# A change to a kernel

A Trainium2 kernel in raw Bass. Each change is traced through the code before it is run; then its result is given, and at the end why.

## The inputs

From the reference program:

~~~python
D_MODEL = 1024
BATCH = 1
SEQ = 512
DEPTH = 2
CONV_CH = D_MODEL // 2
CONV_WIDTH = 31
DIFF_HEADS = 4
DIFF_HEAD_DIM = (D_MODEL // 2) // DIFF_HEADS // 2
DIFF_QK = 2 * DIFF_HEADS * DIFF_HEAD_DIM
DIFF_V = DIFF_HEADS * 2 * DIFF_HEAD_DIM
ROPE_THETA = 500000.0
ROT_DIM = DIFF_HEAD_DIM // 4
GDN_HEADS = 4
GDN_HEAD_DIM = (D_MODEL // 2) // GDN_HEADS
GDN_W = GDN_HEADS * GDN_HEAD_DIM
GDN_CONV = 4
GDN_CHUNK = 64
FOX_HEADS = 4
FOX_HEAD_DIM = (D_MODEL // 2) // FOX_HEADS
FOX_W = FOX_HEADS * FOX_HEAD_DIM
Q_BLOCK = 128
D_FF = ((8 * D_MODEL + 3 * 256 - 1) // (3 * 256)) * 256
EVEN_IN = 2 * CONV_CH + 2 * DIFF_QK + DIFF_V
ODD_IN = 4 * GDN_W + 2 * GDN_HEADS + 3 * FOX_W + FOX_HEADS
MIX_W = CONV_CH + DIFF_V
kernel_name = 'hybrid_conformer_diffattn_gdn_fox'
~~~

The reference program's inputs, by name, type and shape:

~~~text
x: float32 [1, 512, 1024]
mix_norm_w: float32 [2, 1024]
ffn_norm_w: float32 [2, 1024]
final_norm_w: float32 [1024]
w_in_even: float32 [1, 1024, 2560]
conv_w: float32 [1, 31, 512]
conv_b: float32 [1, 512]
conv_ln_w: float32 [1, 512]
conv_ln_b: float32 [1, 512]
lambda_q1: float32 [1, 64]
lambda_k1: float32 [1, 64]
lambda_q2: float32 [1, 64]
lambda_k2: float32 [1, 64]
diff_subln_w: float32 [1, 128]
gdn_conv_w: float32 [1, 4, 1536]
w_in_odd: float32 [1, 1024, 3596]
gdn_a_log: float32 [1, 4]
gdn_dt_bias: float32 [1, 4]
gdn_norm_w: float32 [1, 128]
fox_forget_bias: float32 [1, 4]
w_out: float32 [2, 1024, 1024]
w_gate: float32 [2, 1024, 2816]
w_up: float32 [2, 1024, 2816]
w_down: float32 [2, 2816, 1024]
~~~

## The kernel

This version passes the check below. Parts that the changes do not touch are left out, as marked.

~~~python
import math
import numpy as np
import concourse.bass as bass
from concourse import mybir
P = 128
S = 512
D = 1024
NB = S // P
KD = D // P
FF = 2816
KF = FF // P
H = 4
TAPS, GTAPS = 31, 4
TILE = 1024
# ... lines 15 to 17 left out
T_GU0 = T_OUT0 + KD
T_DN0 = T_GU0 + 2 * KF
T_IN1 = T_DN0 + KF
T_OUT1 = T_IN1 + 29
T_GU1 = T_OUT1 + KD
T_DN1 = T_GU1 + 2 * KF
N_TILES = T_DN1 + KF
E_IN0 = 0
E_OUT0 = E_IN0 + 20
E_GU0 = E_OUT0 + KD
E_DN0 = E_GU0 + 2 * KF
E_IN1 = E_DN0 + KD
E_OUT1 = E_IN1 + 28
E_GU1 = E_OUT1 + KD
E_DN1 = E_GU1 + 2 * KF
HEAD_TILE = 4
RING = 4
# ... lines 35 to 41 stand in the diff
V_CONVB = V_CONVW + 4 * TAPS + 4
V_LNW = V_CONVB + 4
V_LNB = V_LNW + 4
V_SUBLN = V_LNB + 4
V_GCONV = V_SUBLN + 1
V_GNORM = V_GCONV + 12 * GTAPS
# ... lines 48 to 53 left out
GROUPS, SHIFTS, TAP_STEPS = 4, 4, 6
# ... lines 55 to 59 left out
UNROLLED = 28
# ... lines 61 to 78 left out
    return sum(len(gdn_made(engine, j)) for j in range(i % 2, i, 2)) + gdn_made(engine, i).index(name) + 1
# ... lines 80 to 91 left out
        kind = slot[0]
        last = SLOTS[n - 1] if n else ("q", 1)
        after = [[], [], [], []]
# ... lines 95 to 160 left out
def odd_streams():
# ... lines 162 to 169 left out
    gated = [item for a in range(NB) for item in (("gy", a), ("gy_lo", a))]
# ... lines 171 to 177 left out
def shape_constants():
# ... lines 179 to 189 left out
    const = np.concatenate(parts, axis=1).astype(np.float32)
    half = 8
    inv = (1.0 / (np.float32(500000.0) ** (np.arange(half, dtype=np.float32) / half))).astype(np.float32)
    ang = np.arange(S, dtype=np.float32)[:, None] * inv[None, :]
    cos, sin = np.cos(ang).astype(np.float32).T, np.sin(ang).astype(np.float32).T
    rc, rs, perm = np.ones((P, S)), np.zeros((P, S)), np.zeros((P, P))
    for p in range(P):
        q = p % 64
        if q < half:
            rc[p], rs[p], perm[p + half, p] = cos[q], -sin[q], 1.0
        elif q < 2 * half:
# ... lines 201 to 207 stand in the diff
    SC_FOX = float(DH) ** -0.5
    SC_DIFF = 0.125
    size = {f32: 4, f32r: 4, bf16: 2}
    def at(name, shape, dt, offset):
        t = nc.alloc_sbuf_tensor_at(name, [P] + list(shape), dt, offset=offset)
        return t, offset + (int(np.prod(shape)) * size[dt] + 31) // 32 * 32
    base = 16512
    xT, p = at("xT", [KD, S], f32, base)
    raw, p = at("raw", [RAW, TILE], f32, p)
    wring, p = at("wring", [RING, 2, TILE], f32r, p)
    at_H = p
    HH, p = at("HH", [KD, 2, S], f32r, p)
    consts, p = at("consts", [5 + len(LEVELS), P], f32, p)
    at_work = p
    hbuf, p = at("hbuf", [2, S], f32, p)
    sqb, p = at("sqb", [2, S], f32, p)
    squares, _ = at("squares", [4, S], f32, at_work)
    ssq, p = at("ssq", [S], f32, p)
# ... lines 226 to 228 left out
    at_A = p = (p + 2848 - at_H % 256 + 255) // 256 * 256 + at_H % 256
    AA, p = at("AA", [KF, 2, S], f32r, p)
    gbuf, p = at("gbuf", [2, S], f32, p)
    ubuf, p = at("ubuf", [2, S], f32, p)
# ... lines 233 to 236 left out
    rtok, q = at("rtok", [NB], f32, q)
    nst, q = at("nst", [NB], f32, q)
    lam, q = at("lam", [8], f32, q)
    lst, q = at("lst", [8], f32, q)
# ... lines 241 to 243 left out
    ost, q = at("ost", [2, 16], f32, q)
# ... lines 245 to 263 left out
    rope, q = at("rope", [2 * S + P], f32, q)
# ... lines 265 to 269 left out
    first_raw, _ = at("first_raw", [FIRST - RAW, TILE], f32, q)
# ... lines 271 to 280 left out
    cw, _ = at("cw", [4 * GROUPS * TAP_STEPS, 32], f32, at_A + 4 * 2 * S * 4)
# ... lines 282 to 291 left out
    y_low, _ = at("y_low", [H, S], f32r, at_M)
    y_high, _ = at("y_high", [H, S], f32r, at_M + H * S * 4)
# ... lines 294 to 296 left out
    fbuf, _ = at("fbuf", [2, S], f32, at_z)
    FT, _ = at("FT", [2, NB, P], f32, at_z + 2 * S * 4)
    zT, q = at("zT", [H, S], f32, q)
    last_fox, _ = at("last_fox", [2, S], f32r, q)
# ... lines 301 to 304 left out
    cin, _ = at("cin", [S + GTAPS - 1], f32, at_A)
    hrow, _ = at("hrow", [S], f32, at_z)
    rows, q = at("rows", [H, P], f32r, at_A + 3 * 2 * S * 4)
    pairs, q = at("pairs", [2, 4 * NB * H], f32r, q)
    pick, q = at("pick", [16], f32r, q)
    assert q <= at_A + 4 * 2 * S * 4
    q = at_A + 4 * 2 * S * 4
    G8, q = at("G8", [8, H, P], f32, q)
    assert q == at_M
# ... lines 314 to 320 stand in the diff
    lmask = {b: consts[:, 5 + n].bitcast(i32) for n, b in enumerate(LEVELS)}
    def over_heads(ap):
        return ap.unsqueeze(1).broadcast_to([P, H, P])
    def per_head(ap):
        return ap.unsqueeze(2).broadcast_to([P, H, P])
    def blk(b):
        return slice(b * P, (b + 1) * P)
# ... lines 328 to 331 left out
    def vcol(n):
        return vec[:, n:n + 1]
# ... lines 334 to 338 left out
    def sem(name):
        if name not in sems:
            sems[name] = nc.alloc_semaphore(name)
        return sems[name]
    def slot_round(t):
        return t // RING + 1
    def raw_count(t):
        return 16 * (t // RAW + 1 if t < RAW else t // RAW)
# ... lines 347 to 352 left out
    first_loaded = [sem(f"first_loaded{n}") for n in range(FIRST - RAW)]
    gdn_mm, gdn_act, gdn_dve, gdn_pool = [[sem(f"gdn{n}_{e}") for n in range(2)] for e in ("products", "act", "dve", "pool")]
    const_loaded, vec_loaded, rope_loaded, small_loaded = map(sem, ("const_loaded", "vec_loaded", "rope_loaded", "small_loaded"))
    raw_loaded = [sem(f"raw_loaded{n}") for n in range(RAW)]
    hi_ready = [sem(f"hi_ready{n}") for n in range(RING)]
    lo_ready = [sem(f"lo_ready{n}") for n in range(RING)]
    tile_used, evacuated = sem("tile_used"), sem("evacuated")
    feed_hi, feed_sq, ssq_done, h_ready = map(sem, ("feed_hi", "feed_sq", "ssq_done", "h_ready"))
    norm_sum, norm_ms, norm_sqrt, norm_tok, norm_bc, norm_rstd = map(
        sem, ("norm_sum", "norm_ms", "norm_sqrt", "norm_tok", "norm_bc", "norm_rstd"))
    y_ready = sem("y_ready")
    down_done = sem("down_done")
    out_done = sem("out_done")
    dchain = sem("dve_chain")
    UNITS = [(h, i) for h in range(H) for i in range(NB)]
    FINAL = 4
# ... lines 369 to 379 left out
    def _(sp):
        def load_x(part):
            n0, n1 = X_PART.index(part), KD - X_PART[::-1].index(part)
            sp.dma_start(xT[:, n0:n1], x_d[:, n0:n1]).then_inc(x_loaded[part], 16)
        sp.dma_start(vec[:], vec_d).then_inc(vec_loaded, 16)
        load_x(0)
        sp.dma_start(raw[:, 0, 0:S], w_d[0][:, 0:S]).then_inc(sem("half_loaded"), 16)
        load_x(1)
        sp.dma_start(raw[:, 0, S:TILE], w_d[0][:, S:TILE]).then_inc(raw_loaded[0], 16)
        load_x(2)
        sp.dma_start(raw[:, 1], w_d[1]).then_inc(raw_loaded[1], 16)
        load_x(3)
        sp.dma_start(first_raw[:, 0], w_d[2]).then_inc(first_loaded[0], 16)
        load_x(4)
        sp.dma_start(first_raw[:, 1], w_d[3]).then_inc(first_loaded[1], 16)
        sp.dma_start(consts[:, 0:3].rearrange("p a b -> p (a b)"), const_d[:, 0:3 * P]).then_inc(const_loaded, 16)
        sp.dma_start(rowv[0:1, :], row_d).then_inc(small_loaded, 16)
        def replicate(c):
            sp.wait_ge(sem("gated"), c + 1)
            if c == 2:
                sp.wait_ge(sem("conv_mm"), 1)
            elif c == 3:
                sp.wait_ge(tile_used, T_OUT0)
            dst = replicas[c]
            for sh in range(SHIFTS):
                for g in range(GROUPS if c < 2 else GROUPS // 2):
                    sp.dma_start(dst[32 * sh:32 * sh + 32, g], ub[c % 2][32 * g:32 * g + 32, sh:sh + REP]).then_inc(sem(f"replicated{c}"), 16)
        for t in range(FIRST, UNROLLED):
            sp.wait_ge(hi_ready[raw_before(t) % RING], slot_round(raw_before(t)))
            sp.wait_ge(lo_ready[raw_before(t) % RING], slot_round(raw_before(t)))
            sp.dma_start(raw[:, t % RAW], w_d[t]).then_inc(raw_loaded[t % RAW], 16)
            if t == FIRST + RAW - 1:
                sp.dma_start(rope[:], rope_d).then_inc(rope_loaded, 16)
# ... lines 413 to 419 stand in the diff
                sp.wait_ge(hi_ready[behind], done)
# ... lines 421 to 434 stand in the diff
        def lo(t):
            pool.wait_ge(hi_ready[t % RING], slot_round(t))
            if t >= RING:
                pool.wait_ge(tile_used, t - RING + 1)
            nc.gpsimd.tensor_tensor(wring[:, t % RING, 1], raw[:, t % RAW], wring[:, t % RING, 0].bitcast(f32),
                                    ALU.subtract).then_inc(lo_ready[t % RING], 1)
# ... lines 441 to 443 left out
        pool.wait_ge(evacuated, E_IN1)
        nc.gpsimd.memset(cin[:, 0:GTAPS - 1], 0.0).then_inc(sem("cin_zero"), 1)
        pool.wait_ge(sem("gdn_scalars"), 1)
        for kind, a in odd_order():
# ... lines 448 to 456 left out
    def _(act):
        def hi(t):
            if RAW <= t < FIRST:
                act.wait_ge(first_loaded[t - RAW], 16)
            else:
                act.wait_ge(raw_loaded[t % RAW], raw_count(t))
            if t >= RING:
                act.wait_ge(tile_used, t - RING + 1)
            nc.scalar.activation(wring[:, t % RING, 0], raw_tile(t), ACT.Copy).then_inc(hi_ready[t % RING], 1)
# ... lines 466 to 501 stand in the diff
                for j in range(RING):
                    t = td + RING + j
                    act.wait_ge(raw_loaded[t % RAW], r * (16 * RING // RAW) + raw_count(t))
                    act.wait_ge(tile_used, r * RING + (t - RING + 1))
                    nc.scalar.activation(wring[:, t % RING, 0], raw[:, t % RAW], ACT.Copy).then_inc(hi_ready[t % RING], 1)
            for t in range(td + RING + whole * RING, td + KF + (0 if last else RING - LATE)):
                hi(t)
        act.wait_ge(sem("warm_zero"), 1)
        nc.scalar.activation(z8[:].rearrange("p a b -> p (a b)"), rstd[:, 0:8 * NB], ACT.Copy).then_inc(sem("warm_act"), 1)
        act.wait_ge(vec_loaded, 16)
        for n in range(KD):
            act.wait_ge(x_loaded[X_PART[n]], 16)
            feed_hi_(0, n)
            if n < 2:
                act.wait_ge(raw_loaded[0] if n else sem("half_loaded"), 16)
                ins = nc.scalar.activation(wring[:, 0, 0, n * S:(n + 1) * S], raw[:, 0, n * S:(n + 1) * S], ACT.Copy)
                ins.then_inc(hi_ready[0] if n else sem("first_hi"), 1)
# ... lines 519 to 523 left out
        def diff_exp(u):
            n = (u % NB + 1) * P
            for m in range(2):
# ... lines 527 to 529 left out
                nc.scalar.activation(pbuf[:, u % 2, m, 0:n], PS[:, 4 + 2 * (u % 2) + m, 0:n], ACT.Exp,
                                     bias=amax[:, u % 2, m:m + 1],
                                     accum_out=asum[:, u % 2, m:m + 1]).then_inc(sem("diff_exp"), 1)
        def weights_copy(u):
# ... lines 534 to 537 left out
            nc.scalar.activation(WT[:, u % 2, 0:i + 1], PS[:, DIFF_T, 0:(i + 1) * P].rearrange("p (j c) -> p j c", c=P),
                                 ACT.Copy).then_inc(sem("diff_wt"), 1)
        for kind, a in even_order():
            if kind == "qk" and a == (0, 0):
                act.wait_ge(sem("masks_loaded"), 16)
                nc.scalar.activation(mask16[:, 0], ident, ACT.Copy).then_inc(sem("mask16"), 1)
                nc.scalar.activation(mask16[:, 1], cmask, ACT.Copy).then_inc(sem("mask16"), 1)
# ... lines 545 to 560 left out
                act.wait_ge(sem("gated"), a + 1)
# ... lines 562 to 572 left out
            elif kind == "diff_v":
# ... lines 574 to 576 left out
                nc.scalar.activation(osq[:], PS[:, DIFF_V, 0:P], ACT.Square,
                                     accum_out=ost[:, 0, a:a + 1]).then_inc(sem("diff_osq"), 1)
# ... lines 579 to 584 left out
            elif kind == "conv_silu":
                act.wait_ge(sem("ln_scaled"), a + 1)
                nc.scalar.activation(ytmp[:, a], cacc[:, a], ACT.Silu, bias=vcol(V_LNB + a),
                                     scale=vcol(V_LNW + a)).then_inc(sem("y_tmp"), 1)
# ... lines 589 to 660 left out
        def gdn(i, k):
# ... lines 662 to 665 left out
            def product(step):
                act.wait_ge(gdn_mm[st], gdn_count("pe", i, step))
# ... lines 668 to 691 left out
            elif k == STEP_N:
                act.wait_ge(gdn_dve[st], gdn_count("dve", i, "ms"))
                nc.scalar.activation(ost[:, 0, 4 * i:4 * i + 4], ost[:, 0, 4 * i:4 * i + 4], ACT.Sqrt).then_inc(made, 1)
            elif k == STEP_B:
                product(k)
                nc.scalar.activation(qT[:, :, blk(i)], hd(Y), ACT.Copy, scale=vcol(V_GNORM)).then_inc(made, 1)
        def fox_columns(u):
            return (u % NB + 1) * P
        def fox_exp(u):
            n = fox_columns(u)
            act.wait_ge(sem("fox_max"), u + 1)
            nc.scalar.activation(fbuf[:, u % 2, 0:n], PS[:, u % 2, 0:n], ACT.Exp, bias=amax[:, 0, u % 2:u % 2 + 1],
                                 accum_out=asum[:, 0, u % 2:u % 2 + 1]).then_inc(sem("fox_exp"), 1)
        def fox_copy(u):
            n = fox_columns(u)
            act.wait_ge(sem("fox_t"), u + 1)
            nc.scalar.activation(FT[:, u % 2].rearrange("p j c -> p (j c)")[:, 0:n], PS[:, u % 2, 0:n], ACT.Copy).then_inc(sem("fox_wt"), 1)
        def fox_high(u):
            h, i = UNITS[u]
            act.wait_ge(sem("fox_pv"), u + 1)
            nc.scalar.activation(fox_out(h, 0)[:, blk(i)], PS[:, u % 2, 0:P], ACT.Copy).then_inc(sem("fox_hi"), 1)
        for kind, a in odd_order():
# ... lines 714 to 719 left out
            elif kind == "z_silu":
                act.wait_ge(evacuated, E_IN1 + 24 + a + 1)
                nc.scalar.activation(zT[:, a], zT[:, a], ACT.Silu).then_inc(sem("z_silu"), 1)
# ... lines 723 to 728 left out
            elif kind == "gy":
                act.wait_ge(sem("gy_ready"), a + 1)
                nc.scalar.activation(y_high[:, :, blk(a)], qT[:, :, blk(a)], ACT.Copy).then_inc(sem("y_hi"), 1)
        for n in range(KD):
            if n < 4:
                hi(T_OUT1 + RING + n)
            feed(3, n, E_OUT1)
            if n >= 4:
# ... lines 737 to 745 stand in the diff
        seq = [0]
        def link(ins):
            seq[0] += 1
            ins.then_inc(dchain, 1)
            dve.wait_ge(dchain, seq[0])
        def feed_lo(s, n):
            dve.wait_ge(feed_hi, KD * s + n + 1)
            V.scalar_tensor_tensor(HH[:, n, 1], xT[:, n], vcol(V_NORM + KD * s + n), HH[:, n, 0].bitcast(f32),
                                   ALU.mult, ALU.subtract).then_inc(h_ready, 1)
        def add_square(s, n):
            if n == 0:
                return
            dve.wait_ge(feed_sq, KD * s + n + 1)
            if n == 1:
                if s:
                    dve.wait_ge(norm_sum, s)
                V.tensor_tensor(ssq[:], squares[:, 0], squares[:, 1], ALU.add).then_inc(ssq_done, 1)
            else:
                dve.wait_ge(ssq_done, 7 * s + n - 1)
                V.tensor_tensor(ssq[:], ssq[:], squares[:, n % 4], ALU.add).then_inc(ssq_done, 1)
        def norm_rstd_tokens(s, sums):
            dve.wait_ge(norm_sum, s + 1)
            V.tensor_scalar(nst[:], sums, 1.0 / D, 1e-6, ALU.mult, ALU.add).then_inc(norm_ms, 1)
            dve.wait_ge(norm_sqrt, s + 1)
            V.reciprocal(rtok[:], nst[:]).then_inc(norm_tok, 1)
        def norm_copy(s, bank):
            dve.wait_ge(norm_bc, s + 1)
# ... lines 773 to 779 left out
        def residual(n, e, bank):
            V.tensor_tensor(xT[:, n], xT[:, n], PS[:, bank], ALU.add).then_inc(evacuated, 1)
            dve.wait_ge(evacuated, e + 1)
        def ffn(s, tg, eg, last):
            with dve.Fori(0, KF // 2) as r:
                for c in range(2):
                    cnt = r * 2 + (KF * s + c + 1)
                    for u, buf in enumerate((gbuf, ubuf)):
                        dve.wait_ge(tile_used, r * RING + (tg + 2 * c + u + 1))
                        V.tensor_tensor(buf[:, c], PS[:, 2 * c + u], rstd[:], ALU.mult).then_inc(evacuated, 1)
                    dve.wait_ge(evacuated, r * RING + (eg + 2 * c + 2))
                    for u in range(2):
                        j = 2 * c + u
                        t = tg + RING + j
                        if u == 0:
                            dve.wait_ge(sem("gate_silu"), cnt)
                            V.tensor_tensor(ubuf[:, c], gbuf[:, c], ubuf[:, c], ALU.mult).then_inc(sem("ffn_mul"), 1)
                        dve.wait_ge(hi_ready[t % RING], r + slot_round(t))
                        V.tensor_tensor(wring[:, t % RING, 1], raw[:, t % RAW], wring[:, t % RING, 0].bitcast(f32),
                                        ALU.subtract).then_inc(lo_ready[t % RING], 1)
                        if u == 0:
                            dve.wait_ge(sem("ffn_hi"), cnt)
                            V.tensor_tensor(AA[:, bass.ds(r * 2 + c, 1), 1].rearrange("p a b -> p (a b)"), ubuf[:, c],
                                            AA[:, bass.ds(r * 2 + c, 1), 0].rearrange("p a b -> p (a b)").bitcast(f32),
                                            ALU.subtract).then_inc(sem("ffn_lo"), 1)
            td = tg + 2 * KF
            whole = KF // RING - (1 if last else 0)
            with dve.Fori(0, whole) as r:
                for j in range(RING):
                    t = td + RING + j
                    dve.wait_ge(hi_ready[t % RING], r + slot_round(t))
                    V.tensor_tensor(wring[:, t % RING, 1], raw[:, t % RAW], wring[:, t % RING, 0].bitcast(f32),
                                    ALU.subtract).then_inc(lo_ready[t % RING], 1)
            for t in range(td + RING + whole * RING, td + KF + (0 if last else RING - LATE)):
                lo(t)
        def lo(t):
            dve.wait_ge(hi_ready[t % RING], slot_round(t))
            V.tensor_tensor(wring[:, t % RING, 1], raw_tile(t), wring[:, t % RING, 0].bitcast(f32),
                            ALU.subtract).then_inc(lo_ready[t % RING], 1)
        def down(s, td, e0):
            for n in range(KD):
                if n < KD - 1:
                    dve.wait_ge(down_done, (s // 2 - 1) * (KD - 1) + n + 1)
                else:
# ... lines 824 to 836 stand in the diff
                residual(n, e0 + n, (e0 + n) % 4)
                if n:
                    feed_lo(s, n - 1)
                    add_square(s, n - 1)
                    lo(t0 + RING + n - 1)
            feed_lo(s, KD - 1)
            add_square(s, KD - 1)
            lo(t0 + RING + KD - 1)
        dve.wait_ge(vec_loaded, 16)
        for n in range(KD):
            dve.wait_ge(x_loaded[X_PART[n]], 16)
            feed_lo(0, n)
            if n < 2:
                dve.wait_ge(hi_ready[0] if n else sem("first_hi"), 1)
# ... lines 851 to 860 left out
        def rope_finish(j):
# ... lines 862 to 865 left out
            V.tensor_tensor(sqb[:, j % 2], PS[:, QK_BANK[j]], rope[:, S:2 * S], ALU.mult).then_inc(sem("rope_sin"), 1)
            dve.wait_ge(sem("rope_sin"), j + 1)
            V.tensor_tensor(dst, dst, sqb[:, j % 2], ALU.add).then_inc(sem("qk_ready"), 1)
# ... lines 869 to 873 left out
        def diff_combine(u):
# ... lines 875 to 881 left out
            V.scalar_tensor_tensor(wbuf[:, u % 2, 0:n], pbuf[:, u % 2, 1, 0:n], arec[:, u % 2, 1:2],
                                   pbuf[:, u % 2, 0, 0:n], ALU.mult, ALU.add).then_inc(sem("diff_w"), 1)
# ... lines 884 to 892 left out
        for kind, a in even_order():
# ... lines 894 to 911 left out
                    dve.wait_ge(sem("gated"), {2: 1, 3: 1, 4: 2, 5: 2, 6: 3, 7: 3}[a])
# ... lines 913 to 923 left out
                    dve.wait_ge(sem("gated"), c)
# ... lines 925 to 932 left out
                V.tensor_tensor(ub[a % 2][:, PAD:PAD + S], hbuf[:, a % 2], sqb[:, a % 2], ALU.mult).then_inc(sem("gated"), 1)
# ... lines 934 to 944 left out
                    dve.wait_ge(sem("gated"), c + 1)
# ... lines 946 to 1079 left out
        def gdn(i, k):
# ... lines 1081 to 1083 left out
            eg, T = R, kbT
            mine = gdn_dve[st]
            def product(step):
                dve.wait_ge(gdn_mm[st], gdn_count("pe", i, step))
# ... lines 1088 to 1140 left out
            elif k == STEP_N:
# ... lines 1142 to 1147 left out
                V.tensor_tensor(qe, hd(X), per_head(ost[:, 1, some]), ALU.mult).then_inc(mine, 1)
# ... lines 1149 to 1160 left out
        def odd_evac(e):
            dve.wait_ge(tile_used, odd_tile(e) + 1)
            if e == 15:
                for c in range(NB):
                    V.tensor_scalar(vd[:, c], PS[:, c], rtok[:, c:c + 1], None, ALU.mult).then_inc(evacuated, 1)
            elif 16 <= e < 24:
                h, key = (e - 16) // 2, e % 2
                V.scalar_tensor_tensor((kd if key else qd)[:, h], PS[:, 2 + e % 2], 1.0 if key else SC_FOX, rstd[:], ALU.mult, ALU.mult).then_inc(evacuated, 1)
            elif e >= 24:
                dve.wait_ge(sem("fox_pv"), H * NB)
                V.tensor_tensor(zT[:, e - 24], PS[:, 2 + e % 2], rstd[:], ALU.mult).then_inc(evacuated, 1)
# ... lines 1172 to 1185 left out
        for kind, a in odd_order():
            if kind == "gdn":
                gdn(*a)
            elif kind == "evac":
                odd_evac(a)
                lo(odd_tile(a) + RING)
            else:
# ... lines 1193 to 1204 stand in the diff
            return nc.tensor.matmul(out, lhsT, rhs, start=start, stop=stop)
        def product(out, w, x, start, stop):
            mm(out, w[0], x[0], start, False)
            mm(out, w[0], x[1], False, False)
            return mm(out, w[1], x[0], False, stop)
        def wpair(slot, cols):
            return wring[:, slot, 0, cols], wring[:, slot, 1, cols]
        def arrived(t):
            pe.wait_ge(hi_ready[t % RING], slot_round(t))
            pe.wait_ge(lo_ready[t % RING], slot_round(t))
        def stationary(t, e, src, feed=None):
            arrived(t)
            if e >= 4:
                pe.wait_ge(evacuated, e - 3)
            for k in range(KD):
                if feed is not None:
                    pe.wait_ge(h_ready, feed + k + 1)
                last = product(PS[:, e % 4], wpair(t % RING, blk(k)), (src[:, k, 0], src[:, k, 1]), k == 0, k == KD - 1)
            last.then_inc(tile_used, 1)
        def moving(t0, j, e0):
            arrived(t0 + j)
            for m in range(2):
                k = 2 * j + m
                w = wpair((t0 + j) % RING, slice(m * S, (m + 1) * S))
                for b in range(NB):
                    if k == 0:
                        pe.wait_ge(evacuated, e0 + b - 3)
                    last = product(PS[:, (e0 + b) % 4], (HH[:, k, 0, blk(b)], HH[:, k, 1, blk(b)]), w, k == 0, k == KD - 1)
            last.then_inc(tile_used, 1)
        def token_sum(out, src, start=True, stop=True):
            return mm(out, src, ones[:, 0:1], start, stop)
        def spread(out, col):
            return mm(out, col.to_broadcast([P, P]), ident)
        def norm_stats(s, bank):
            pe.wait_ge(ssq_done, 7 * (s + 1))
            for b in range(NB):
                last = token_sum(PS[:, bank, b:b + 1], ssq[:, blk(b)])
            last.then_inc(norm_sum, 1)
        def norm_spread(s, bank):
            pe.wait_ge(norm_tok, s + 1)
            for b in range(NB):
                last = spread(PS[:, bank, blk(b)], rtok[:, b:b + 1])
            last.then_inc(norm_bc, 1)
# ... lines 1248 to 1289 left out
        for kind, a in even_order():
# ... lines 1291 to 1384 left out
            elif kind == "out_heads":
# ... lines 1386 to 1392 left out
                for k in range(k0, k1):
                    pe.wait_ge(y_ready, k + 1)
                    product(PS[:, n], wpair((T_OUT0 + n) % RING, blk((k + 4) % KD)), (AA[:, k, 0], AA[:, k, 1]), k == 0, False)
        for n, k in [(n, k) for k in (4, 5) for n in range(RING)] + [(n, k) for n in range(RING) for k in (6, 7)]:
            pe.wait_ge(y_ready, k + 1)
            last = product(PS[:, n], wpair((T_OUT0 + n) % RING, blk((k + 4) % KD)), (AA[:, k, 0], AA[:, k, 1]), False, k == KD - 1)
            if k == KD - 1:
                last.then_inc(tile_used, 1)
        for n in range(RING, KD):
            arrived(T_OUT0 + n)
            pe.wait_ge(evacuated, E_OUT0 + n - 3)
# ... lines 1404 to 1410 stand in the diff
                    norm_stats(norm, 7)
                if j == 1:
                    norm_spread(norm, 7)
            with pe.Fori(1, KF // 2) as r:
                for j in range(RING):
                    t = tg + j
                    slot = t % RING
                    pe.wait_ge(hi_ready[slot], r + slot_round(t))
                    pe.wait_ge(lo_ready[slot], r + slot_round(t))
                    pe.wait_ge(evacuated, r * RING + (eg + j - 3))
# ... lines 1421 to 1428 stand in the diff
                for n in range(KD):
                    last = product(PS[:, n], wpair((td + k) % RING, blk(n)), (AA[:, k, 0], AA[:, k, 1]), k == 0, False)
                last.then_inc(tile_used, 1)
            with pe.Fori(1, KF // RING) as r:
                for j in range(RING):
                    t = td + j
                    pe.wait_ge(hi_ready[t % RING], r + slot_round(t))
                    pe.wait_ge(lo_ready[t % RING], r + slot_round(t))
                    pe.wait_ge(sem("ffn_lo"), r * RING + (KF * s + j + 1))
                    a = [AA[:, bass.ds(r * RING + j, 1), m].rearrange("p a b -> p (a b)") for m in range(2)]
                    for n in range(KD):
                        last = product(PS[:, n], wpair(t % RING, blk(n)), a, False, False)
                    last.then_inc(tile_used, 1)
            rest = range(KF // RING * RING, KF)
            for k in rest:
                arrived(td + k)
            pe.wait_ge(sem("ffn_lo"), KF * (s + 1))
            for n in range(KD):
                for k in rest:
                    last = product(PS[:, n], wpair((td + k) % RING, blk(n)), (AA[:, k, 0], AA[:, k, 1]), False, k == KF - 1)
                    if n == KD - 1:
# ... lines 1450 to 1456 stand in the diff
                pe.wait_ge(sem("g_sums"), 1)
            elif m == 7:
                pe.wait_ge(sem("rows_ready"), 1)
            elif m >= 2:
                pe.wait_ge(sem("tok_ready"), m - 1)
            src = kT[:, m] if m < H else sqb[:, m % 2]
# ... lines 1463 to 1467 left out
        for k in range(KD):
            for e in range(2):
                if k == 0:
                    pe.wait_ge(evacuated, E_DN0 + e + 1)
                pe.wait_ge(h_ready, 2 * KD + k + 1)
                last = product(PS[:, e], wpair((T_IN1 + e) % RING, blk(k)), (HH[:, k, 0], HH[:, k, 1]), k == 0, k == KD - 1)
                if k == KD - 1:
                    last.then_inc(tile_used, 1)
# ... lines 1476 to 1478 left out
        for e in range(12):
            if e >= 2:
                stationary(odd_tile(e), E_IN1 + e, HH)
            if e == HEAD_TILE - 1:
# ... lines 1483 to 1485 left out
                last.then_inc(tile_used, 1)
# ... lines 1487 to 1619 left out
        for kind, a in odd_order():
# ... lines 1621 to 1639 left out
            elif kind == "out1":
                n, k = a
                if k == 0:
                    arrived(T_OUT1 + n)
                    if n >= 2:
                        pe.wait_ge(evacuated, E_OUT1 - 3 + n)
# ... lines 1646 to 1649 left out
        def head_out(n, start):
            for h in range(H):
                pe.wait_ge(y_ready, KD + NB)
                last = product(PS[:, n % 4], wpair((T_OUT1 + n) % RING, blk(h)), (y_high[:, h], y_low[:, h]), start and h == 0, h == H - 1)
            last.then_inc(tile_used, 1)
        for n in range(RING):
            head_out(n, False)
        for n in range(RING, KD):
            arrived(T_OUT1 + n)
            pe.wait_ge(evacuated, E_OUT1 + n - 3)
# ... lines 1660 to 1676 stand in the diff
           gdn_a_log, gdn_dt_bias, gdn_norm_w, fox_forget_bias, w_out, w_gate, w_up, w_down):
    import concourse.bacc as bacc
    from concourse.bass_utils import run_bass_kernel_spmd
    f = np.asarray
    def chunks(w):
        k, n = w.shape
        return w.reshape(k // P, P, n // P, P).transpose(2, 1, 0, 3).reshape(n // P, P, k // P * P)
    def movers(w):
        return w.reshape(4, 2, P, S).transpose(0, 2, 1, 3).reshape(4, P, 2 * S)
# ... lines 1686 to 1714 left out
    kind, block, head = np.arange(P) % 64 // 16, np.arange(P) % 16 // 4, np.arange(P) % 4
    place = np.arange(4)
    pick = [(kind == n)[:, None] * (block[:, None] == place) for n in (0, 2, 3)] + [-1.0 * (kind == 1)[:, None] * (head[:, None] == place)]
    pick = np.concatenate(pick, axis=1).astype(np.float32)
    split = np.where((kind == 1)[:, None], block[:, None] == place, head[:, None] == place).astype(np.float32)
    vecs = np.ascontiguousarray(np.concatenate(
        norms + [taps, direct, cols(f(conv_b)[0]), cols(f(conv_ln_w)[0]), cols(f(conv_ln_b)[0]),
                 cols(f(diff_subln_w)[0]), cols(f(gdn_conv_w)[0].T), cols(f(gdn_norm_w)[0]), lams, np.tile(np.eye(32, dtype=np.float32), (SHIFTS, 1)), pick, split], axis=1))
    assert vecs.shape == (P, N_VEC)
    row = np.concatenate([f(gdn_a_log)[0], f(gdn_dt_bias)[0], f(fox_forget_bias)[0]]).reshape(1, 12)
    xt = np.ascontiguousarray(f(x)[0].T.reshape(KD, P, S).transpose(1, 0, 2))
    const, rope = shape_constants()
# ... lines 1727 to 1736 stand in the diff
~~~

## The check

Each version is built for the chip and then run in the instruction-level simulator with its race detector on. The run must end, and the outputs must be finite and agree with the reference within bounds. A version can fail by a data race, a semaphore race, a deadlock, NaN or inf, wrong values, a read of memory that it has not written, or a refusal by the build. The simulator fills memory that was never written with NaN and refuses most reads of bytes that still belong to an earlier tile.

## Change 1, to the kernel above

~~~diff
--- before.py
+++ after.py
@@ -35,7 +35,8 @@
 RAW = 2
 FIRST = 4
 WARM = 3
-LAST_ADDED = 4
+TURNED = 18
+ROW_AFTER, RESIDUAL_AFTER = T_GU1 + 6, T_GU1 + 7
 LATE = KF % RING
 V_NORM = 0
 V_CONVW = 40
@@ -201,7 +202,7 @@
             rc[p], rs[p], perm[p - half, p] = cos[q - half], sin[q - half], 1.0
     rope = np.concatenate([rc, rs, perm], axis=1).astype(np.float32)
     return const, rope
-def build(nc, x_d, w_d, vec_d, row_d, const_d, rope_d, out_d):
+def build(nc, x_d, w_d, vec_d, row_d, const_d, rope_d, final_d, out_d):
     f32, f32r, i32, bf16 = mybir.dt.float32, mybir.dt.float32r, mybir.dt.int32, mybir.dt.bfloat16
     ALU, ACT, AX = mybir.AluOpType, mybir.ActivationFunctionType, mybir.AxisListType
     DH = 128
@@ -314,7 +315,11 @@
     G5, _ = at("G5", [5, H, P], f32, at_work)
     gbufs = [[G8[:, n] for n in range(6)], [G8[:, 6], G8[:, 7]] + [G5[:, n] for n in range(4)]]
     St_b = G5[:, 4]
-    outT, _ = at("outT", [KD, S], f32, at_H)
+    outT, _ = at("outT", [NB, 2, S], f32, at_H)
+    resid, _ = at("resid", [NB, 2, S], f32, base)
+    turned, _ = at("turned", [NB, KD, P], f32, at_A + TURNED * 2 * S * 4)
+    final_w, q = at("final_w", [2, S], f32, at_work)
+    unread, q = at("unread", [2, S], f32, q)
     PS = nc.alloc_psum_tensor("PS", [P, 8, S], f32)
     ident, cums, ones = consts[:, 0], consts[:, 1], consts[:, 2]
     cmask, dmask = consts[:, 3], consts[:, 4]
@@ -413,7 +418,8 @@
                 sp.dma_start(consts[:, 3:].rearrange("p a b -> p (a b)"), const_d[:, 3 * P:]).then_inc(sem("masks_loaded"), 16)
             if t in REPLICATE_AFTER:
                 replicate(REPLICATE_AFTER.index(t))
-        with sp.Fori(UNROLLED // RING, N_TILES // RING) as r:
+        loop_end = (T_GU1 + RING - 1) // RING
+        with sp.Fori(UNROLLED // RING, loop_end) as r:
             for j in range(RING):
                 behind = (j - RAW) % RING
                 done = r if j < RAW else r + 1
@@ -421,14 +427,29 @@
                 sp.wait_ge(lo_ready[behind], done)
                 src = w_d[bass.ds(r * RING + j, 1)].rearrange("a p c -> (a p) c")
                 sp.dma_start(raw[:, j % RAW], src).then_inc(raw_loaded[j % RAW], 16)
-        for t in range(N_TILES // RING * RING, N_TILES):
+        def residual_blocks(m):
+            a, b = m // 4, m % 4
+            if m == 0:
+                sp.wait_ge(sem("resid_turned"), KD)
+                sp.wait_ge(feed_sq, KD * FINAL)
+            to = resid[32 * b:32 * b + 32].rearrange("p t u (n x c) -> p (t u n) x c", x=4, c=32)
+            from_ = turned[32 * a:32 * a + 32].rearrange("p t n (x c) -> p (t n) x c", c=32)
+            sp.dma_start(to[:, :, a], from_[:, :, b]).then_inc(sem("resid_loaded"), 16)
+        for t in range(loop_end * RING, N_TILES):
             sp.wait_ge(hi_ready[(t - RAW) % RING], slot_round(t - RAW))
             sp.wait_ge(lo_ready[(t - RAW) % RING], slot_round(t - RAW))
             sp.dma_start(raw[:, t % RAW], w_d[t]).then_inc(raw_loaded[t % RAW], 16)
-        for n in range(KD):
-            sp.wait_ge(sem("out_ready"), n + 1)
-            sp.dma_start(out_d[:, n], outT[:, n]).then_inc(out_done, 16)
-        sp.wait_ge(out_done, 16 * KD)
+            if t == ROW_AFTER:
+                sp.wait_ge(ssq_done, 7 * FINAL)
+                sp.dma_start(final_w[:].rearrange("p a b -> p (a b)"), final_d).then_inc(sem("final_loaded"), 16)
+            if t >= RESIDUAL_AFTER and (t - RESIDUAL_AFTER) % 2 == 0 and (t - RESIDUAL_AFTER) // 2 < 16:
+                residual_blocks((t - RESIDUAL_AFTER) // 2)
+        for n in range(NB - 1):
+            sp.wait_ge(sem("out_ready"), 2 * n + 2)
+            sp.dma_start(out_d[n], outT[:, n].rearrange("p a b -> p (a b)")).then_inc(out_done, 16)
+        sp.wait_ge(sem("out_ready"), 2 * NB - 1)
+        sp.dma_start(out_d[NB - 1][:, S:D], outT[:, NB - 1, 1]).then_inc(out_done, 16)
+        sp.wait_ge(out_done, 16 * (NB + 1))
     @block.gpsimd
     def _(pool):
         nc.gpsimd.memset(rstd[:], 0.0).then_inc(sem("warm_zero"), 1)
@@ -466,36 +487,40 @@
         def feed_hi_(s, n):
             nc.scalar.activation(HH[:, n, 0], xT[:, n], ACT.Copy, scale=vcol(V_NORM + KD * s + n)).then_inc(feed_hi, 1)
         def feed_square(s, n):
-            if n >= 4 and (s < FINAL or n - 4 <= LAST_ADDED):
+            if n >= 4:
                 act.wait_ge(ssq_done, 7 * s + max(n - 4, 1))
             elif s:
                 act.wait_ge(ssq_done, 7 * s)
             nc.scalar.activation(squares[:, n % 4], xT[:, n], ACT.Square).then_inc(feed_sq, 1)
         def feed(s, n, e0):
             act.wait_ge(evacuated, e0 + n + 1)
-            if s < FINAL:
-                feed_hi_(s, n)
+            feed_hi_(s, n)
             feed_square(s, n)
         def norm_root(s):
             act.wait_ge(norm_ms, s + 1)
             nc.scalar.activation(nst[:], nst[:], ACT.Sqrt).then_inc(norm_sqrt, 1)
         def ffn(s, tg, eg, last):
             g0 = KF * s
-            with act.Fori(0, KF // 2) as r:
-                for c in range(2):
-                    done = r * 2 + (g0 + c + 1)
-                    act.wait_ge(evacuated, r * RING + (eg + 2 * c + 1))
-                    nc.scalar.activation(gbuf[:, c], gbuf[:, c], ACT.Silu).then_inc(sem("gate_silu"), 1)
-                    for u in range(2):
-                        j = 2 * c + u
-                        t = tg + RING + j
-                        if u:
-                            act.wait_ge(sem("ffn_mul"), done)
-                            nc.scalar.activation(AA[:, bass.ds(r * 2 + c, 1), 0].rearrange("p a b -> p (a b)"),
-                                                 ubuf[:, c], ACT.Copy).then_inc(sem("ffn_hi"), 1)
-                        act.wait_ge(raw_loaded[t % RAW], r * (16 * RING // RAW) + raw_count(t))
-                        act.wait_ge(tile_used, r * RING + (t - RING + 1))
-                        nc.scalar.activation(wring[:, t % RING, 0], raw[:, t % RAW], ACT.Copy).then_inc(hi_ready[t % RING], 1)
+            def gated(first, end):
+                with act.Fori(first, end) as r:
+                    for c in range(2):
+                        done = r * 2 + (g0 + c + 1)
+                        act.wait_ge(evacuated, r * RING + (eg + 2 * c + 1))
+                        nc.scalar.activation(gbuf[:, c], gbuf[:, c], ACT.Silu).then_inc(sem("gate_silu"), 1)
+                        for u in range(2):
+                            j = 2 * c + u
+                            t = tg + RING + j
+                            if u:
+                                act.wait_ge(sem("ffn_mul"), done)
+                                nc.scalar.activation(AA[:, bass.ds(r * 2 + c, 1), 0].rearrange("p a b -> p (a b)"),
+                                                     ubuf[:, c], ACT.Copy).then_inc(sem("ffn_hi"), 1)
+                            act.wait_ge(raw_loaded[t % RAW], r * (16 * RING // RAW) + raw_count(t))
+                            act.wait_ge(tile_used, r * RING + (t - RING + 1))
+                            nc.scalar.activation(wring[:, t % RING, 0], raw[:, t % RAW], ACT.Copy).then_inc(hi_ready[t % RING], 1)
+            gated(0, TURNED // 2)
+            if last:
+                act.wait_ge(sem("resid_loaded"), 16 * 16)
+            gated(TURNED // 2, KF // 2)
             td = tg + 2 * KF
             whole = KF // RING - (1 if last else 0)
             with act.Fori(0, whole) as r:
@@ -737,9 +762,17 @@
                 hi(T_OUT1 + RING + n)
         norm_root(3)
         ffn(1, T_GU1, E_GU1, True)
-        for n in range(KD):
-            feed(4, n, E_DN1)
-        norm_root(4)
+        for n in range(NB):
+            for u in range(2):
+                act.wait_ge(sem("final_x"), 2 * n + u + 1)
+                nc.scalar.activation(unread[:, u], resid[:, n, u], ACT.Square, accum_out=ost[:, 0, 2 * n + u:2 * n + u + 1]).then_inc(sem("final_sq"), 1)
+            act.wait_ge(sem("final_sq"), 2 * n + 2)
+            act.wait_ge(sem("final_ms"), n + 1)
+            nc.scalar.activation(lst[:, n:n + 1], ost[:, 0, 2 * n + 1:2 * n + 2], ACT.Sqrt, bias=nst[:, n:n + 1], scale=1.0 / D).then_inc(sem("final_root"), 1)
+        act.wait_ge(sem("final_rec"), NB)
+        nc.scalar.activation(outT[:, NB - 1, 0], outT[:, NB - 1, 0], ACT.Copy, scale=rtok[:, NB - 1:NB]).then_inc(sem("out_first"), 1)
+        act.wait_ge(sem("out_first"), 1)
+        nc.scalar.dma_start(out_d[NB - 1][:, 0:S], outT[:, NB - 1, 0]).then_inc(out_done, 16)
     @block.vector
     def _(dve):
         V = nc.vector
@@ -824,13 +857,10 @@
                     dve.wait_ge(tile_used, td + KF)
                 residual(n, e0 + n, n)
                 if n:
-                    if s < FINAL:
-                        feed_lo(s, n - 1)
-                    if s < FINAL or n - 1 <= LAST_ADDED:
-                        add_square(s, n - 1)
-            if s < FINAL:
-                feed_lo(s, KD - 1)
-                add_square(s, KD - 1)
+                    feed_lo(s, n - 1)
+                    add_square(s, n - 1)
+            feed_lo(s, KD - 1)
+            add_square(s, KD - 1)
         def out_proj(s, t0, e0):
             for n in range(KD):
                 dve.wait_ge(tile_used, t0 + n + 1)
@@ -1193,12 +1223,33 @@
                 rest(kind, a)
         out_proj(3, T_OUT1, E_OUT1)
         norm_finish(3, 7)
+        for n in range(KD):
+            V.transpose(turned[:, :, n], xT[:, n].rearrange("p (t c) -> p t c", c=P)).then_inc(sem("resid_turned"), 1)
         ffn(1, T_GU1, E_GU1, True)
-        down(4, T_DN1, E_DN1)
-        norm_rstd_tokens(4, PS[:, 0:NB, 0])
-        dve.wait_ge(norm_bc, FINAL + 1)
-        for n in range(KD):
-            V.scalar_tensor_tensor(outT[:, n], xT[:, n], vcol(V_NORM + KD * FINAL + n), PS[:, 4], ALU.mult, ALU.mult).then_inc(sem("out_ready"), 1)
+        dve.wait_ge(sem("resid_loaded"), 16 * 16)
+        dve.wait_ge(sem("final_loaded"), 16)
+        for n in range(NB):
+            def final_sum(u):
+                dve.wait_ge(sem("token_down"), 2 * n + u + 1)
+                V.tensor_tensor(resid[:, n, u], resid[:, n, u], PS[:, 2 * n + u], ALU.add).then_inc(sem("final_x"), 1)
+            final_sum(0)
+            dve.wait_ge(sem("final_sq"), 2 * n + 1)
+            V.tensor_scalar(nst[:, n:n + 1], ost[:, 0, 2 * n:2 * n + 1], 1.0 / D, 1e-6, ALU.mult, ALU.add).then_inc(sem("final_ms"), 1)
+            if n == NB - 1:
+                V.tensor_tensor(outT[:, n, 0], resid[:, n, 0], final_w[:, 0], ALU.mult)
+            final_sum(1)
+            if n == NB - 1:
+                dve.wait_ge(sem("final_x"), 2 * NB)
+                V.tensor_tensor(outT[:, n, 1], resid[:, n, 1], final_w[:, 1], ALU.mult).then_inc(sem("final_weighted"), 1)
+            dve.wait_ge(sem("final_root"), n + 1)
+            V.reciprocal(rtok[:, n:n + 1], lst[:, n:n + 1]).then_inc(sem("final_rec"), 1)
+            dve.wait_ge(sem("final_rec"), n + 1)
+            if n < NB - 1:
+                for u in range(2):
+                    V.scalar_tensor_tensor(outT[:, n, u], resid[:, n, u], rtok[:, n:n + 1], final_w[:, u], ALU.mult, ALU.mult).then_inc(sem("out_ready"), 1)
+            else:
+                dve.wait_ge(sem("final_weighted"), 1)
+                V.tensor_scalar(outT[:, n, 1], outT[:, n, 1], rtok[:, n:n + 1], None, ALU.mult).then_inc(sem("out_ready"), 1)
     @block.tensor
     def _(pe):
         def mm(out, lhsT, rhs, start=True, stop=True):
@@ -1404,7 +1455,7 @@
             for k in range(KD):
                 last = product(PS[:, n % 4], wpair((T_OUT0 + n) % RING, blk((k + 4) % KD)), (AA[:, k, 0], AA[:, k, 1]), k == 0, k == KD - 1)
             last.then_inc(tile_used, 1)
-        def ffn(s, tg, eg, norm):
+        def gate_up(s, tg, eg, norm):
             for j in range(RING):
                 stationary(tg + j, eg + j, HH, feed=KD * norm if j == 0 else None)
                 if j == 0:
@@ -1421,8 +1472,8 @@
                     for k in range(KD):
                         last = product(PS[:, j], wpair(slot, blk(k)), (HH[:, k, 0], HH[:, k, 1]), k == 0, k == KD - 1)
                     last.then_inc(tile_used, 1)
-            td = tg + 2 * KF
-            pe.wait_ge(evacuated, eg + 2 * KF)
+        def down(s, td):
+            pe.wait_ge(evacuated, E_GU0 + 2 * KF)
             for k in range(RING):
                 arrived(td + k)
                 pe.wait_ge(sem("ffn_lo"), KF * s + k + 1)
@@ -1450,7 +1501,8 @@
                         last.then_inc(tile_used, 1)
                 if n < KD - 1:
                     last.then_inc(down_done, 1)
-        ffn(0, T_GU0, E_GU0, 1)
+        gate_up(0, T_GU0, E_GU0, 1)
+        down(0, T_DN0)
         def tok_transpose(m):
             pe.wait_ge(sem("gsilu"), m + 5)
             if m == 6:
@@ -1660,17 +1712,26 @@
             for k in range(H):
                 product(PS[:, n % 4], wpair((T_OUT1 + n) % RING, blk((k + 4) % KD)), (fox_out(k, 0), fox_out(k, 1)), k == 0, False)
             head_out(n, False)
-        ffn(1, T_GU1, E_GU1, 3)
-        pe.wait_ge(ssq_done, 7 * FINAL + LAST_ADDED)
-        pe.wait_ge(evacuated, E_DN1 + 5)
-        for b in range(NB):
-            token_sum(PS[:, b, 0:1], ssq[:, blk(b)], True, False)
-        for n in range(LAST_ADDED + 1, KD):
-            pe.wait_ge(feed_sq, KD * FINAL + n + 1)
-            for b in range(NB):
-                last = token_sum(PS[:, b, 0:1], squares[:, n % 4, blk(b)], False, n == KD - 1)
-        last.then_inc(norm_sum, 1)
-        norm_spread(4, 4)
+        gate_up(1, T_GU1, E_GU1, 3)
+        def token_down(n, u, k):
+            return product(PS[:, 2 * n + u], (AA[:, k, 0, blk(n)], AA[:, k, 1, blk(n)]), wpair((T_DN1 + k) % RING, slice(u * S, (u + 1) * S)),
+                           k == 0, k == KF - 1)
+        pe.wait_ge(evacuated, E_GU1 + 2 * KF)
+        for k in range(KF - RING):
+            arrived(T_DN1 + k)
+            pe.wait_ge(sem("ffn_lo"), KF + k + 1)
+            for n in range(NB):
+                for u in range(2):
+                    last = token_down(n, u, k)
+            last.then_inc(tile_used, 1)
+        pe.wait_ge(sem("ffn_lo"), 2 * KF)
+        for n in range(NB):
+            for u in range(2):
+                for k in range(KF - RING, KF):
+                    if n + u == 0:
+                        arrived(T_DN1 + k)
+                    last = token_down(n, u, k)
+                last.then_inc(sem("token_down"), 1)
     block.__exit__(None, None, None)
 def kernel(x, mix_norm_w, ffn_norm_w, final_norm_w, w_in_even, conv_w, conv_b, conv_ln_w, conv_ln_b,
            lambda_q1, lambda_k1, lambda_q2, lambda_k2, diff_subln_w, gdn_conv_w, w_in_odd,
@@ -1727,10 +1788,10 @@
     nc = bacc.Bacc("TRN2", target_bir_lowering=False, num_devices=1)
     f32 = mybir.dt.float32
     arrays = {"x_t": xt, "w_stream": stream, "vectors": vecs, "row": row,
-              "shape_const": const, "rope_const": rope}
+              "shape_const": const, "rope_const": rope, "final_row": np.tile(f(final_norm_w).reshape(1, D), (P, 1))}
     args = [nc.dram_tensor(n, a.shape, f32, kind="ExternalInput").ap() for n, a in arrays.items()]
-    out = nc.dram_tensor("out_t", (P, KD, S), f32, kind="ExternalOutput").ap()
+    out = nc.dram_tensor("out_t", (NB, P, D), f32, kind="ExternalOutput").ap()
     build(nc, *args, out)
     r = run_bass_kernel_spmd(nc, [arrays], core_ids=[0])
     got = r.results[0]["out_t"]
-    return np.ascontiguousarray(got.transpose(2, 1, 0).reshape(1, S, D))
+    return np.ascontiguousarray(got.reshape(1, S, D))
~~~

### Trace

1. Hunks in order.
 - Constants: `LAST_ADDED` goes; `TURNED = 18`, `ROW_AFTER`, `RESIDUAL_AFTER` come.
 - `build` takes `final_d`.
 - SBUF: `outT` becomes [NB,2,S] on `at_H`; `resid` lies on `base` (xT), `turned` on AA slot 18, `final_w` and `unread` on `at_work`.
 - SP: the loop ends at `loop_end`; the unrolled tail adds the weight-row DMA, 16 residual DMAs and new stores.
 - ACT: simpler feeds, `gated` split at trip 9, a new final phase.
 - DVE: `down` simplified, eight transposes, a new final phase.
 - PE: `ffn` split into `gate_up` and `down`; `token_down` fills banks 0-7.
 - Host: `final_row` input, output (NB,P,D).

2. Sizes. `turned` is 4·8·128·4 = 16384 bytes, and an AA slot is 2·512·4 = 4096, so it covers slots 18-21, the last of KF = 22. `resid` is 4·2·512·4 = 16384, exactly xT. `outT` takes the first half of HH (32768). `final_w` and `unread` take 8192, exactly hbuf and sqb, so they end where `ssq` starts. No total grows.

3. SP bounds. The line for `T_OUT0` is left out; 20 input evacuations and `UNROLLED = 28` agree with T_OUT0 = 20. Then T_GU0 = 28, T_DN0 = 72, T_IN1 = 94, T_OUT1 = 123, T_GU1 = 131, T_DN1 = 175, N_TILES = 197. `loop_end` = 134//4 = 33, so the loop covers 28..131 and the tail 132..196. At t = 132 the wait is `hi_ready[2]` at slot_round(130) = 33, as the loop would have had. The row goes at 137; block m goes at 138 + 2m, last 168. All lie in the tail, so 16 blocks give `resid_loaded` 256.

4. Can SP's new waits stall the ring? Tile 137 waits for hi and lo of 135. DVE makes lo(135) in the first `ffn` trip, after the eight transposes. `ssq_done` 28 and `resid_turned` 8 precede that lo, and `feed_sq` 32 is ACT's before its `ffn`. They are met on arrival. ACT halts after `gated(0, 9)`, whose last hi is tile 131+4+32+3 = 170. SP issues block 15 after tile 168, which needs hi and lo of 166, trip 7. SP cannot depend on the halted trip. No cycle.

5. Is xT overwritten while in use? Block 0 waits for `resid_turned` 8 and `feed_sq` 32. DVE's transposes follow its `feed_lo` reads on a strict FIFO queue, and ACT's squares follow its `feed_hi` reads. The old residual adds are gone, and nothing printed reads xT later. `residual` itself waits on `evacuated`, so the transposes see finished sums. Closed.

6. Is AA 18-21 free for `turned`, and freed in time? The transposes come after `out_proj(3)`, which waits `tile_used` for all eight output tiles, so the PE has finished reading the mixer buffers that alias AA. Slots 0-17 are written in trips 0-8. Trip 9 writes slot 18 after ACT's wait for 256, the full count of all DMAs; as the Trainium skill's DMA page says, only the full increment means landing. DVE's low half follows `ffn_hi`, so it inherits that wait.

7. Index map of the turn. DVE transposes 32x32 blocks only (the Trainium skill, VectorE), hence turned[32a+i, t, n, 32b+k] = xT[32a+k, n, 128t+32b+i]. The DMA takes partitions 32a.., sub-block b, into resid partitions 32b.., sub-block a: resid[32b+i, t, 128n+32a+k]. That is token 128t+32b+i, feature 128n+32a+k. (t u n) on one side and (t n) on the other both count 32 with stride 128. For m = 0, (a,b) = (0,0); m = 6, (1,2); m = 15, (3,3): all sixteen blocks. Partitions come from dim 0 alone; runs are 128 bytes. Every byte of `resid` gets written.

8. `final_w` on squares 0 and 1. The DMA waits `ssq_done` 28, DVE's last add for norm 3, which follows every square. Squares 2 and 3 become `unread`, first written by ACT after `final_x`, later still. The removed final feeds wrote the only later squares. Closed.

9. PE. `down(0, T_DN0)` waits E_GU0 + 44, the former value, and its body uses only s and td. For layer 1, `evacuated` E_GU1 + 44 means DVE has drained banks 0-3, and before that read bank 7 in `norm_finish`; banks 4-6 belong to earlier mixers. Tile k holds 128 FF rows by 1024 features, since the old code took `blk(n)` columns as stationary; moving `slice(u*S, ...)` gives features 512u... Output is tokens by features, one bank per group, with `k == 0` starting each.

10. Ring at the end. k = 0..17 raise `tile_used` to T_DN1 + 18. The last hi, td+21, waits for tile_used td+18. Tiles 18..21 stay in four slots and are needed by all eight groups. `ffn_lo` waits run from 23 to 40, then 44. Met. DVE reads bank 2n+u after its `token_down` while PE writes later banks: no bank is shared.

11. Final phase, n = 0: `token_down` 1, sum, `final_x` 1, square, `final_sq` 1, nst, `final_ms` 1; then u = 1, `final_x` 2, `final_sq` 2, root, reciprocal. Each side waits only for what the other, itself or the PE has issued earlier. The second half uses sqrt(ost/D + nst) with eps once. DVE's read of resid after `final_root` is ordered through ACT's `final_x` wait. `unread` is rewritten only after ACT waited `final_sq` 2n+2.

12. n = 3. `outT[:, 3, 0]` carries no increment; is ACT's read ordered? DVE later waits `final_x` 8, then makes reciprocal 4; strict FIFO puts the product before `final_rec` 4, which ACT awaits. Its resid input is covered by `final_sq` 7. Half 1 waits `final_weighted`. HH is unread by then.

13. Stores. `out_ready` reaches 2, 4, 6, then 7 = 2·NB − 1. Five DMAs, four from SP and one from ACT after `out_first`, make 80 = 16·(NB+1). Argument order matches `arrays`, and the reshape to (1, S, D) follows token order.

14. Every place closes. The riskiest access is the overwrite of AA 18-21 beneath residual DMAs, held by `act.wait_ge(sem("resid_loaded"), 16 * 16)`. Left-out aliases and the builder's view of the 3-D transpose remain small doubts. The forecast is a pass.

Verdict before the run: it passes the check (chance of passing: 84 in 100).

### Result

The version passed the check. It also gave the right result on a Trainium2 chip.

## Why change 1 passed

A near version failed with a data race:

~~~text
RaceCondition: Single-core race (core 0)
WRITE(AA_60) without proper synchronization with prior op READ(turned_126) that updates resid_loaded to 256, but this WRITE only waited on resid_loaded >= 240. The prior op is SDMA packets on HWDGE queue of SP (qSPDynamicHW) engines 0,1,2,3,4,5,6,7,8,9,10,11,12,13,14,15 (#248 on engine 0).
Prior Instruction I-460 :  SP DMACopy out=[dt.float32@resid_125_set+393312:[[4096, 32], [128, 32], [1, 32]]] in=[dt.float32@turned_126_set+393312:[[4096, 32], [128, 32], [1, 32]]] queue=qSPDynamicHW mode=Copy oob_is_err=True cce_op=AluOpType.bypass single_packet=False ant_dge_precooked=False  update:S[resid_loaded]+=16
[cut]
~~~

From that version to this one:

~~~diff
--- before.py
+++ after.py
@@ -37,5 +37,5 @@
 WARM = 3
 TURNED = 18
-ROW_AFTER, RESIDUAL_AFTER = T_GU1 + 9, T_GU1 + 11
+ROW_AFTER, RESIDUAL_AFTER = T_GU1 + 6, T_GU1 + 7
 LATE = KF % RING
 V_NORM = 0
@@ -502,19 +502,24 @@
         def ffn(s, tg, eg, last):
             g0 = KF * s
-            with act.Fori(0, KF // 2) as r:
-                for c in range(2):
-                    done = r * 2 + (g0 + c + 1)
-                    act.wait_ge(evacuated, r * RING + (eg + 2 * c + 1))
-                    nc.scalar.activation(gbuf[:, c], gbuf[:, c], ACT.Silu).then_inc(sem("gate_silu"), 1)
-                    for u in range(2):
-                        j = 2 * c + u
-                        t = tg + RING + j
-                        if u:
-                            act.wait_ge(sem("ffn_mul"), done)
-                            nc.scalar.activation(AA[:, bass.ds(r * 2 + c, 1), 0].rearrange("p a b -> p (a b)"),
-                                                 ubuf[:, c], ACT.Copy).then_inc(sem("ffn_hi"), 1)
-                        act.wait_ge(raw_loaded[t % RAW], r * (16 * RING // RAW) + raw_count(t))
-                        act.wait_ge(tile_used, r * RING + (t - RING + 1))
-                        nc.scalar.activation(wring[:, t % RING, 0], raw[:, t % RAW], ACT.Copy).then_inc(hi_ready[t % RING], 1)
+            def gated(first, end):
+                with act.Fori(first, end) as r:
+                    for c in range(2):
+                        done = r * 2 + (g0 + c + 1)
+                        act.wait_ge(evacuated, r * RING + (eg + 2 * c + 1))
+                        nc.scalar.activation(gbuf[:, c], gbuf[:, c], ACT.Silu).then_inc(sem("gate_silu"), 1)
+                        for u in range(2):
+                            j = 2 * c + u
+                            t = tg + RING + j
+                            if u:
+                                act.wait_ge(sem("ffn_mul"), done)
+                                nc.scalar.activation(AA[:, bass.ds(r * 2 + c, 1), 0].rearrange("p a b -> p (a b)"),
+                                                     ubuf[:, c], ACT.Copy).then_inc(sem("ffn_hi"), 1)
+                            act.wait_ge(raw_loaded[t % RAW], r * (16 * RING // RAW) + raw_count(t))
+                            act.wait_ge(tile_used, r * RING + (t - RING + 1))
+                            nc.scalar.activation(wring[:, t % RING, 0], raw[:, t % RAW], ACT.Copy).then_inc(hi_ready[t % RING], 1)
+            gated(0, TURNED // 2)
+            if last:
+                act.wait_ge(sem("resid_loaded"), 16 * 16)
+            gated(TURNED // 2, KF // 2)
             td = tg + 2 * KF
             whole = KF // RING - (1 if last else 0)
~~~

The place most easily broken is `turned`, which lies on AA slots 18 to 21 while the feed-forward fills AA. Sixteen DMAs read `turned`, and trip 9 of `gated` writes slot `r * 2 + c` = 18. ACT keeps this right with `act.wait_ge(sem("resid_loaded"), 16 * 16)` before `gated(TURNED // 2, KF // 2)`. DVE's low half waits for `ffn_hi`, so it inherits the order.

The near version had no such wait and issued its last residual block after tile 131 + 11 + 30 = 172. Its message names the pair: a write to AA against the DMA's read of `turned`, with 240 ordered and 256 needed. The 240 likely comes from queue order. ACT's copy into slot 18 follows the load of tile 171, which is behind block 14, not block 15. The new constant puts block 15 after tile 168, so both hunks bear on the order; each alone was not run.

The deciding rule is from the DMA page of the Trainium skill: only the full increment means that everything has landed. The added wait cannot hang, because tile 168 needs tile 166, which ACT converts in trip 7, before the halt.

The trace in hindsight. Step 6 decided it: it names slots 18 to 21, trip 9 and the wait for 256, the very pair of the near version's message. Step 4 closes the matching risk of a hang, and its counts hold: 170 for the last tile before the halt, 166 in trip 7. Step 3 rests on the left-out line for `T_OUT0`, inferred as 20, and step 9 on left-out code for the earlier uses of banks 4 to 7. Step 14 left two doubts, the aliases and the builder's view of the 3-D transpose; the check settles both for the simulator, and the right result on the chip agrees.

To carry over. When a change lays a DMA's source over a buffer that a later loop refills, find the first trip that writes those slots and look for a wait on the full count of all those DMAs before it. Then check that the DMAs' issue does not depend on that trip.
